# A change to a kernel

A Trainium2 kernel in Tile. Each change is traced through the code before it is run; then its result is given, and at the end why.

## The inputs

From the reference program:

~~~python
D_MODEL = 1024
BATCH = 1
SEQ = 2048
DEPTH = 1
CTX_LEN = 256
GRID_W = 64
CHUNK = 128
ROWS_PER_CHUNK = CHUNK // GRID_W
GM_HEADS = 8
GM_HEAD_DIM = 128
GM_WIDTH = GM_HEADS * GM_HEAD_DIM
SSD_HEADS = 16
SSD_HEAD_DIM = 64
SSD_WIDTH = SSD_HEADS * SSD_HEAD_DIM
SSD_STATE = 128
SSD_GROUPS = 2
SSD_HPG = SSD_HEADS // SSD_GROUPS
SSD_CONV = 5
SSD_CHUNK = 128
CONV_CH = SSD_WIDTH + 2 * SSD_GROUPS * SSD_STATE
SSD_IN_WIDTH = SSD_WIDTH + CONV_CH + 2 * SSD_HEADS
MIX_WIDTH = GM_WIDTH + SSD_WIDTH
IN_WIDTH = 2 * GM_WIDTH + SSD_IN_WIDTH
FFN_HIDDEN = -(-8 * D_MODEL // (3 * 256)) * 256
N_MOD = 6
EPS = 1e-6
kernel_name = "hybrid_gmlp_ssd_dit_block"
_first_inputs = setup_inputs
_narrow_inputs = setup_inputs
~~~

The reference program's inputs, by name, type and shape:

~~~text
x: float32 [1, 2048, 1024]
c: float32 [1, 1024]
ctx: float32 [1, 256, 1024]
c_ctx: float32 [1024]
w_ada: float32 [1, 1024, 6144]
b_ada: float32 [1, 6144]
norm1_w: float32 [1, 1024]
w_in: float32 [1, 1024, 4640]
gm_norm_w: float32 [1, 1024]
gm_ws: float32 [1, 8, 128, 128]
gm_bs: float32 [1, 8, 128]
conv_w: float32 [1, 5, 1536]
conv_b: float32 [1, 1536]
ssd_A_log: float32 [1, 2, 16]
ssd_dt_bias: float32 [1, 2, 16]
ssd_D: float32 [1, 16]
ssd_norm_w: float32 [1, 1024]
w_out: float32 [1, 2048, 1024]
norm2_w: float32 [1, 1024]
ffn_w13: float32 [1, 1024, 5632]
ffn_w2: float32 [1, 2816, 1024]
final_norm_w: float32 [1024]
~~~

## The kernel

This version passes the check below. Parts that the changes do not touch are left out, as marked.

~~~python
from contextlib import ExitStack
import concourse.bass as bass
import concourse.tile as tile
from concourse import bass_utils, mybir
from concourse._compat import with_exitstack
F32 = mybir.dt.float32
F32R = mybir.dt.float32r
I32 = mybir.dt.int32
AF = mybir.ActivationFunctionType
ALU = mybir.AluOpType
PSUM = bass.MemoryType.PSUM
P = 128
D = 1024
KT = D // P
SEQ = 2048
CTX = 256
NCH = SEQ // P
NCC = CTX // P
TB = 512
# ... lines 20 to 36 stand in the diff
HID = 2816
NJ = HID // P
EPS = 1e-6
GELU_C = 0.7978845608028654
GELU_A = 0.044715
U_XBC = 0
# ... lines 43 to 46 left out
U_F = U_O + 16
# ... lines 48 to 61 left out
C_ID = 512
C_N = 640
R_X = 0
R_B = 512
R_C = 640
R_WF = 768
# ... lines 68 to 74 stand in the diff
    keep = ctx.enter_context(tc.tile_pool(name="keep", bufs=1))
# ... lines 76 to 82 stand in the diff
    pss = ctx.enter_context(tc.tile_pool(name="pss", bufs=4, space=PSUM))
# ... lines 84 to 93 stand in the diff
        return sp.tile([P, 64], F32, name="sml", tag="sml")
    def mmp():
        return psm.tile([P, TB], F32, name="mmp", tag="mmp")
    def smp():
# ... lines 98 to 105 stand in the diff
    fscr = [tc.dram_tile([1, 4 * 32 * P], F32, name=f"fscr{i}") for i in range(4)]
    hscr = [tc.dram_tile([P, D], F32, name=f"hscr{i}") for i in range(NCH)]
    zscr = [tc.dram_tile([P, D], F32, name=f"zscr{i}") for i in range(NCH)]
    mscr = [tc.dram_tile([P, SEQ], F32, name=f"mscr{i}") for i in range(8)]
    gmscr = [tc.dram_tile([P, SEQ], F32, name=f"gmscr{i}") for i in range(8)]
    sscr = [tc.dram_tile([D, TB], F32, name=f"sscr{i}") for i in range(4)]
    rscr = [tc.dram_tile([1, TB], F32, name=f"rscr{i}") for i in range(4)]
    r2scr = [tc.dram_tile([1, TB], F32, name=f"r2scr{i}") for i in range(4)]
    x2scr = [tc.dram_tile([P, SEQ], F32, name=f"x2scr{i}") for i in range(8)]
    vec = keep.tile([P, V_N], F32, name="vec")
    DMA.dma_start(vec, vecs)
    cc_sb = keep.tile([P, KT, 2], F32, name="cc_sb")
    DMA.dma_start(cc_sb, cc)
    ident = keep.tile([P, P], F32, name="ident")
    DMA.dma_start(ident, csts[:, C_ID:C_ID + P])
    ones = keep.tile([P, P], F32, name="ones")
    V.memset(ones, 1.0)
    eps_t = keep.tile([P, 1], F32, name="eps_t")
    V.memset(eps_t, EPS)
    m_sb = keep.tile([P, 48, 2], F32, name="m_sb")
    a1 = keep.tile([P, KT, 2], F32, name="a1")
    a2 = keep.tile([P, KT], F32, name="a2")
    sc_t = keep.tile([P, KT, 2], F32, name="sc_t")
    S.activation(sc_t, cc_sb, AF.Tanh, scale=0.5)
    V.scalar_tensor_tensor(out=sc_t, in0=sc_t, scalar=1.0, in1=cc_sb, op0=ALU.add, op1=ALU.mult)
# ... lines 131 to 144 left out
        V.tensor_tensor(out=m_sb[:, 0:16, :], in0=pt[:, :32].rearrange("p (a b) -> p a b", b=2),
                        in1=bc(vec[:, V_BADA:V_BADA + 16].rearrange("p (a o) -> p a o", o=1), 2), op=ALU.add)
# ... lines 147 to 163 left out
        V.tensor_tensor(out=m_sb[:, 16:48, 0], in0=mr[:, :, 0], in1=mr[:, :, 1], op=ALU.add)
        V.tensor_tensor(out=m_sb[:, 16:48, 0], in0=m_sb[:, 16:48, 0], in1=vec[:, V_BADA + 16:V_BADA + 48], op=ALU.add)
        V.scalar_tensor_tensor(out=a2, in0=m_sb[:, 32:40, 0], scalar=1.0, in1=vec[:, V_N2:V_N2 + 8], op0=ALU.add, op1=ALU.mult)
# ... lines 167 to 171 left out
    for _ in range(2):
        for j0 in range(0, NJ, JG):
# ... lines 174 to 187 left out
    def load_unit(u):
        eng = G if u >= U_F else V
        st = ws.tile([P, D], F32, name="ws", tag="ws")
        DMA.dma_start(st, wall[u])
        hi = wp.tile([P, D], F32R, name="whi", tag="whi")
        lo = wp.tile([P, D], F32R, name="wlo", tag="wlo")
        S.copy(hi, st)
        eng.tensor_tensor(out=lo, in0=st, in1=hi.bitcast(F32), op=ALU.subtract)
# ... lines 196 to 202 left out
    def newton(ms, w):
# ... lines 204 to 206 left out
        V.tensor_scalar(out=yi, in0=ms.bitcast(I32), scalar1=1, scalar2=None, op0=ALU.arith_shift_right)
        V.tensor_scalar(out=yi, in0=yi, scalar1=-1, scalar2=0x5F3759DF, op0=ALU.mult, op1=ALU.add)
        for _ in range(3):
            V.tensor_tensor(out=a, in0=y, in1=y, op=ALU.mult)
            V.scalar_tensor_tensor(out=a, in0=a, scalar=-0.5, in1=ms, op0=ALU.mult, op1=ALU.mult)
            V.scalar_tensor_tensor(out=y, in0=a, scalar=1.5, in1=y, op0=ALU.add, op1=ALU.mult)
        return y
    def rstd_of(ps, n, mk):
        rb, t = mk(), mk()
        S.activation(rb[:, :n], ps[:, :n], AF.Ln, scale=1.0 / D, bias=eps_t)
        S.activation(rb[:, :n], rb[:, :n], AF.Exp, scale=-0.5)
        V.scalar_tensor_tensor(out=t[:, :n], in0=rb[:, :n], scalar=-0.5 / D, in1=rb[:, :n], op0=ALU.mult, op1=ALU.mult)
        V.scalar_tensor_tensor(out=t[:, :n], in0=ps[:, :n], scalar=EPS * D, in1=t[:, :n], op0=ALU.add, op1=ALU.mult)
        V.scalar_tensor_tensor(out=rb[:, :n], in0=t[:, :n], scalar=1.5, in1=rb[:, :n], op0=ALU.add, op1=ALU.mult)
        return rb
    def rstd_bcast(xs, n, mk):
        ps = smp()
        for k in range(KT):
            sq = mk()
            S.activation(sq[:, :n], xs[k][:, :n], AF.Square)
            PE.matmul(ps[:, :n], lhsT=ones, rhs=sq[:, :n], start=(k == 0), stop=(k == KT - 1))
        return rstd_of(ps, n, mk)
    def sq_acc(acc, x, mk):
        sq = mk()
        S.activation(sq[:, :TB], x, AF.Square)
        if acc is None:
            return sq
        G.tensor_tensor(out=acc[:, :TB], in0=acc[:, :TB], in1=sq[:, :TB], op=ALU.add)
# ... lines 235 to 242 stand in the diff
        acc = None
        for k in range(KT):
            t = mk()
            DMA.dma_start(t[:, :TB], xT[k * P:(k + 1) * P, tb * TB:(tb + 1) * TB])
            acc = sq_acc(acc, t[:, :TB], mk)
            yield
        rstd_store(acc, rscr[tb], mk)
        yield
    def load_rb(src, mk):
# ... lines 252 to 263 stand in the diff
            t = xin()
            DMA.dma_start(t[:, :TB], xT[k * P:(k + 1) * P, tb * TB:(tb + 1) * TB])
            h = actt()
# ... lines 267 to 285 stand in the diff
        in1=bc(vec[:, V_N1:V_N1 + 8].rearrange("p (a o) -> p a o", o=1), 2), op0=ALU.add, op1=ALU.mult)
    cw = cst.tile([P, 12, 6], F32, name="cw")
    V.tensor_scalar(out=cw[:, :, 0:5], in0=vec[:, V_CW:V_CW + 60].rearrange("p (a b) -> p a b", b=5),
                    scalar1=0.5, scalar2=None, op0=ALU.mult)
    V.tensor_scalar(out=cw[:, :, 5], in0=vec[:, V_CB:V_CB + 12], scalar1=0.5, scalar2=None, op0=ALU.mult)
    masks = cst.tile([P, C_ID], F32, name="masks")
    DMA.dma_start(masks, csts[:, 0:C_ID])
    row = cst.tile([P, 80], F32, name="row")
    DMA.dma_start(row, rows.broadcast_to([P, 80]))
    WDN = (KT - 1) * 32 + P
    wd_hi = cst.tile([P, WDN], F32R, name="wd_hi")
    wd_lo = cst.tile([P, WDN], F32R, name="wd_lo")
    wd = ws.tile([P, D], F32, name="ws", tag="ws")[:, :WDN]
    G.memset(wd[:, KT * 32:], 0.0)
    DMA.dma_start(wd[:, :KT * 32], wdt)
    S.copy(wd_hi, wd)
    V.tensor_tensor(out=wd_lo, in0=wd, in1=wd_hi.bitcast(F32), op=ALU.subtract)
    negA = cst.tile([P, 32], F32, name="negA")
    S.activation(negA, row[:, 32:64], AF.Exp)
    V.tensor_scalar(out=negA, in0=negA, scalar1=-1.0, scalar2=None, op0=ALU.mult)
    NT = NCH + NCC
# ... lines 307 to 310 left out
    ddt = cst.tile([P, NT, 32], F32, name="ddt")
    tot = cst.tile([P, NT, 32], F32, name="tot")
    halo = cst.tile([P, 12, 2], F32, name="halo")
    def dt_block(c0, stat):
        nch = sum(n for n, _ in stat) // P
        ps = smp()
        i = 0
        for n, xs in stat:
# ... lines 319 to 329 left out
        V.tensor_tensor(out=v3(r), in0=v3(ps), in1=row[:, 0:32].rearrange("p (o b) -> p o b", o=1).broadcast_to([P, nch, 32]), op=ALU.add)
# ... lines 331 to 334 left out
        V.scalar_tensor_tensor(out=dt, in0=v3(r), scalar=0.0, in1=v3(e), op0=ALU.max, op1=ALU.add)
        a = r
        V.tensor_tensor(out=v3(a), in0=dt, in1=negA.rearrange("p (o b) -> p o b", o=1).broadcast_to([P, nch, 32]), op=ALU.mult)
# ... lines 338 to 343 left out
        cs = slice(c0, c0 + nch)
        V.tensor_copy(acs[:, cs, :], v3(pi))
        V.tensor_scalar(out=nacs[:, cs, :], in0=acs[:, cs, 16:32], scalar1=-1.0, scalar2=None, op0=ALU.mult)
        for q in range(2):
            pq = smp()
            c4 = c0 + q * 4
            PE.transpose(out=pq[:, :P], in_=acs[:, c4:c4 + 4, :].rearrange("p a b -> p (a b)"), identity=ident)
            t = tma()
            S.copy(t[:, :P], pq[:, :P])
            DMA.dma_start(fscr[c4 // 4].rearrange("o (r x) -> (o r) x", x=P), t[:, :P])
        S.activation(eac[:, cs, :], v3(pi), AF.Exp)
        S.activation(ddt[:, cs, :], v3(px), AF.Exp)
        V.tensor_tensor(out=ddt[:, cs, :], in0=ddt[:, cs, :], in1=dt, op=ALU.mult)
        S.activation(tot[:, cs, :], v3(pt), AF.Exp)
    def conv(raw, ch, n):
        acc = tma()
        S.activation(acc[:, :n], raw[:, 0:n], AF.Identity, scale=cw[:, ch, 0:1], bias=cw[:, ch, 5:6])
        for j in range(1, 5):
            V.scalar_tensor_tensor(out=acc[:, :n], in0=raw[:, j:j + n], scalar=cw[:, ch, j:j + 1], in1=acc[:, :n],
                                   op0=ALU.mult, op1=ALU.add)
        th = tma()
        S.activation(th[:, :n], acc[:, :n], AF.Tanh)
        V.scalar_tensor_tensor(out=acc[:, :n], in0=th[:, :n], scalar=1.0, in1=acc[:, :n], op0=ALU.add, op1=ALU.mult)
        return acc
    def to_tok(o, n, q, ch):
# ... lines 369 to 377 stand in the diff
                      t[:, :n].rearrange("p (c x) -> p c x", x=P))
# ... lines 379 to 390 stand in the diff
                if ch < 10:
                    to_tok(o, TB, q, ch)
                if ch in (8, 9):
                    bt[j] = o
                if ch >= 10:
                    g = ch - 10
# ... lines 397 to 406 stand in the diff
                                        in1=masks[:, m:m + P].rearrange("p (o x) -> p o x", o=1).broadcast_to([P, 4, P]), op=ALU.mult)
# ... lines 408 to 414 stand in the diff
            rc = None
            if hc is not None:
                psc = mmp()
                cs = slice(256, 258) if ch >= 10 else slice(0, 258)
                mm3(psc[:, cs], [(hi[:, k * P:(k + 1) * P], lo[:, k * P:(k + 1) * P], hc[k][:, 0, cs], hc[k][:, 1, cs]) for k in range(KT)])
                S.copy(raws[0][:, 0:2], psc[:, 256:258])
                if ch < 10:
                    rc = tmp()
                    S.copy(rc[:, 2:258], psc[:, 0:256])
                    G.memset(rc[:, 0:2], 0.0)
                    G.memset(rc[:, 258:260], 0.0)
            else:
                G.memset(raws[0][:, 0:2], 0.0)
            for j in range(2):
                ps = mmp()
                mm3(ps, [(hi[:, k * P:(k + 1) * P], lo[:, k * P:(k + 1) * P], hs[j][k][:, 0, :], hs[j][k][:, 1, :]) for k in range(KT)])
                S.copy(raws[j][:, 2:514], ps)
                if j == 0:
                    G.tensor_copy(raws[1][:, 0:2], raws[0][:, 512:514])
                    if blk == 1:
                        G.tensor_copy(halo[:, ch, :], raws[0][:, 2:4])
                else:
                    G.tensor_copy(raws[0][:, 514:516], raws[1][:, 2:4])
                    if blk == 1:
                        G.memset(raws[1][:, 514:516], 0.0)
# ... lines 440 to 449 stand in the diff
        V.scalar_tensor_tensor(out=s[:, :TB], in0=s[:, :TB], scalar=1.0, in1=ps, op0=ALU.add, op1=ALU.mult)
        S.activation(s[:, :TB], s[:, :TB], AF.Tanh, scale=GELU_C)
        V.scalar_tensor_tensor(out=s[:, :TB], in0=s[:, :TB], scalar=1.0, in1=ps, op0=ALU.add, op1=ALU.mult)
        return s
    def stat_terms(hs, c, us, off):
        j, cc_ = divmod(c, 4)
        cs = slice(cc_ * P, (cc_ + 1) * P)
        r = []
        for k in range(KT):
            hi, lo = us[k // 2]
            fs = slice((k % 2) * TB, (k % 2 + 1) * TB)
            r.append((hs[j][k][:, 0, cs], hs[j][k][:, 1, cs], hi[:, fs], lo[:, fs]))
        return r
    def proj_u(blk, hs):
        for h0 in range(0, 8, 2):
            us = [unit(U_U + h0), unit(U_U + h0 + 1)]
            for j in range(2):
                ts_ = slice((blk * 2 + j) * TB, (blk * 2 + j + 1) * TB)
                for i, (hi, lo) in enumerate(us):
                    m = tmp()
                    DMA.dma_start(m[:, :TB], mscr[h0 + i][:, ts_])
                    ps = mmp()
                    mm3(ps, [(hi[:, k * P:(k + 1) * P], lo[:, k * P:(k + 1) * P], hs[j][k][:, 0, :], hs[j][k][:, 1, :]) for k in range(KT)])
# ... lines 473 to 476 left out
    def proj_v(blk, hs):
        def mixing(hh, j, vh):
            ts_ = slice((blk * 2 + j) * TB, (blk * 2 + j + 1) * TB)
            for h in range(4):
                hd = hh * 4 + h
                gw = sp.tile([P, 2, P], F32, name="gw", tag="gw", bufs=2)
                DMA.dma_start(gw[:, 0, :], gmw[:, hd * P:(hd + 1) * P])
                DMA.dma_start(gw[:, 1, :], gmb[:, hd * P:(hd + 1) * P].broadcast_to([P, P]))
                ps = smp()
                for c in range(4):
                    PE.matmul(ps[:, c * P:(c + 1) * P], lhsT=vh[c][:, h * P:(h + 1) * P], rhs=gw[:, 0, :], start=True, stop=True)
                m = tmp()
                V.scalar_tensor_tensor(out=m[:, :TB].rearrange("p (c x) -> p c x", x=P), in0=ps.rearrange("p (c x) -> p c x", x=P),
                                       scalar=vec[:, V_GN + hd:V_GN + hd + 1], in1=gw[:, 1:2, :].broadcast_to([P, 4, P]),
                                       op0=ALU.mult, op1=ALU.add)
                DMA.dma_start(mscr[hd][:, ts_], m[:, :TB])
        prev = None
        for hh in range(2):
            us = [unit(U_V + hh * 4 + i) for i in range(4)]
            for j in range(2):
                vh = []
                for c in range(4):
                    ps = mmp()
                    mm3(ps, stat_terms(hs, j * 4 + c, us, 0))
                    v = gelu2(ps, xin)
                    sq = tmp()
                    ms = sml()[:, :4]
                    for h in range(4):
                        S.activation(sq[:, h * P:(h + 1) * P], v[:, h * P:(h + 1) * P], AF.Square, accum_out=ms[:, h:h + 1])
                    V.tensor_scalar(out=ms, in0=ms, scalar1=1.0 / P, scalar2=4 * EPS, op0=ALU.mult, op1=ALU.add)
                    r = newton(ms, 4)
                    G.tensor_tensor(out=v[:, :TB].rearrange("p (a b) -> p a b", b=P), in0=v[:, :TB].rearrange("p (a b) -> p a b", b=P),
                                    in1=bc(r.rearrange("p (a o) -> p a o", o=1), P), op=ALU.mult)
                    vh.append(v)
                    if c == 1 and prev is not None:
# ... lines 512 to 519 stand in the diff
            us = [unit(U_Z + g * 4 + i) for i in range(4)]
            for c in range(8):
                ps = mmp()
                mm3(ps, stat_terms(hs, c, us, 0))
                t = tmp()
                S.activation(t[:, :TB], ps, AF.Tanh, scale=0.5)
                V.scalar_tensor_tensor(out=t[:, :TB], in0=t[:, :TB], scalar=1.0, in1=ps, op0=ALU.add, op1=ALU.mult)
                DMA.dma_start(zscr[blk * 8 + c][:, g * TB:(g + 1) * TB], t[:, :TB])
                yield
    def state_in(rc, g, ci, d):
        xd = tma()
        o = d * 16 + g * 8
        G.tensor_tensor(out=xd[:, :TB].rearrange("p (a b) -> p a b", b=HD),
# ... lines 533 to 540 stand in the diff
        if h is None:
            hn = pool.tile([P, TB], F32, name=f"h{d}{g}", tag=f"h{d}{g}")
            V.tensor_copy(hn, ps)
            return hn
        o = d * 16 + g * 8
        t = tma()
        G.tensor_tensor(out=t[:, :TB].rearrange("p (a b) -> p a b", b=HD), in0=h.rearrange("p (a b) -> p a b", b=HD),
                        in1=bc(tot[:, ci, o:o + 8].rearrange("p (a o) -> p a o", o=1), HD), op=ALU.mult)
        V.tensor_tensor(out=h, in0=t[:, :TB], in1=ps, op=ALU.add)
        return h
    hst = {}
    def load_rec(pool, ci, g, full):
        rc = pool.tile([P, R_N], F32, name="rec_sb", tag="rec_sb")
        w = R_N if full else R_C
        DMA.dma_start(rc[:, :w], rec[ci // 4][g][ci % 4][:, :w])
        return rc
    def ssd_ctx(rp, hp):
        for g in range(2):
            c0, c1 = load_rec(rp, 16, g, False), load_rec(rp, 17, g, False)
            for d, order in ((0, ((16, c0), (17, c1))), (1, ((17, c1), (16, c0)))):
                h = None
                for ci, rc in order:
                    h = state_step(hp, rc, g, ci, d, h)
                hst[(d, g)] = h
                yield
    def ssd_bwd(rp, hp, chunks):
        for c in chunks:
            for g in range(2):
                DMA.dma_start(hscr[c][:, g * TB:(g + 1) * TB], hst[(1, g)])
                if c > 0:
# ... lines 571 to 579 stand in the diff
            fb, bb = tma()[:, :TB], tma()[:, :TB]
            o = ((c % 4) * 32 + h0) * P
            DMA.dma_start(fb, fscr[c // 4][:, o:o + TB].broadcast_to([P, TB]))
            DMA.dma_start(bb, fscr[c // 4][:, o + 16 * P:o + 16 * P + TB].broadcast_to([P, TB]))
            A = tma()[:, :TB]
            for e in range(4):
                es = slice(e * P, (e + 1) * P)
                h = h0 + e
                S.activation(bb[:, es], bb[:, es], AF.Identity, bias=nacs[:, c, h:h + 1])
                V.scalar_tensor_tensor(out=fb[:, es], in0=fb[:, es], scalar=acs[:, c, h:h + 1], in1=bb[:, es], op0=ALU.subtract, op1=ALU.min)
                S.activation(A[:, es], rc[:, R_WF:R_WF + P], AF.Copy, scale=dt_sb[:, c, h:h + 1])
                V.scalar_tensor_tensor(out=A[:, es], in0=rc[:, R_WB:R_WB + P], scalar=dt_sb[:, c, 16 + h:17 + h], in1=A[:, es], op0=ALU.mult, op1=ALU.add)
            S.activation(fb, fb, AF.Exp)
# ... lines 593 to 657 stand in the diff
            t = xin()
            if half == 0:
                DMA.dma_start(t[:, :TB], gmscr[k][:, tb * TB:(tb + 1) * TB])
                sn = 0.5
            else:
                DMA.dma_start(t[:, :TB], sscr[tb][k * P:(k + 1) * P, :])
                sn = vec[:, V_SN + k:V_SN + k + 1]
            a = actt()
            S.activation(a[:, 0, :], t[:, :TB], AF.Copy, scale=sn)
            V.scalar_tensor_tensor(out=a[:, 1, :], in0=t[:, :TB], scalar=sn, in1=a[:, 0, :].bitcast(F32), op0=ALU.mult, op1=ALU.subtract)
            hj.append(a)
        return hj
    def out_half(blk, half, hs):
        acc = [None, None]
        for m0 in range(0, 8, 2):
            us = [unit(U_O + half * 8 + m0), unit(U_O + half * 8 + m0 + 1)]
            for j in range(2):
                ts_ = slice((blk * 2 + j) * TB, (blk * 2 + j + 1) * TB)
                for i, (hi, lo) in enumerate(us):
                    m = m0 + i
                    ps = mmp()
                    mm3(ps, [(hi[:, k * P:(k + 1) * P], lo[:, k * P:(k + 1) * P], hs[j][k][:, 0, :], hs[j][k][:, 1, :]) for k in range(KT)])
                    t = tmp()
# ... lines 681 to 688 left out
    def early(gen, total, lead, fn, box):
        for i in range(total):
            if i == total - lead:
                box.extend(fn())
            if next(gen, 0) is StopIteration:
                break
            yield
        yield from gen
    def run(*gens):
# ... lines 698 to 700 left out
        while len(done) < len(live):
            for i, l in enumerate(live):
                if i in done:
                    continue
                l[2] += l[1] if main[0] is not None else 1
                while l[2] >= 1:
                    l[2] -= 1
                    try:
                        next(l[0])
                    except StopIteration:
                        done.add(i)
                        break
    def chain(*gens):
        for g in gens:
            yield from g
# ... lines 716 to 739 stand in the diff
    run((chain(proj_v(1, hs), proj_u(1, hs), early(proj_z(1, hs), 16, LEAD, lambda: [load_h1(j, load_rb(rscr[j], tmp)) for j in range(2)], h0)), 1),
        (chain(ssd_ctx(rp, hp), ssd_bwd(rp, hp, range(15, 7, -1)), stats_x(0, tma), stats_x(1, tma), ada_rest(tma)), 1.4))
    hs = h0
    for _ in xbc(0, hs, None):
        pass
    dt_block(0, stat(hs))
    m1, m0, s0, s1, h2 = [], [], [], [], []
    run((chain(proj_z(0, hs), proj_v(0, hs), early(proj_u(0, hs), 16, 6, lambda: [load_mix(2, 0), load_mix(3, 0)], m1),
# ... lines 748 to 754 stand in the diff
        for k in range(KT):
            t = xin()
            DMA.dma_start(t[:, :TB], x2scr[k][:, tb * TB:(tb + 1) * TB])
            h = actt()
            modulate(t, rb, h, 0, TB, a2[:, k:k + 1], m_sb[:, 24 + k, 0:1])
            hj.append(h)
        return hj
# ... lines 762 to 767 stand in the diff
        acts = []
        for jj in range(j0, j0 + n):
            ug = unit(U_F + 3 * jj)
            uu = unit(U_F + 3 * jj + 1)
            for j in range(2):
                pg, pu = mmp(), mmp()
                for ps, (hi, lo) in ((pg, ug), (pu, uu)):
                    mm3(ps, [(hi[:, k * P:(k + 1) * P], lo[:, k * P:(k + 1) * P], hs[j][k][:, 0, :], hs[j][k][:, 1, :]) for k in range(KT)])
                t = tmp()[:, :TB]
                S.activation(t, pg, AF.Silu)
                V.tensor_tensor(out=t, in0=t, in1=pu, op=ALU.mult)
                a = a2p.tile([P, 2, TB], F32R, name="act2", tag="act2")
                S.copy(a[:, 0, :], t)
                V.tensor_tensor(out=a[:, 1, :], in0=t, in1=a[:, 0, :].bitcast(F32), op=ALU.subtract)
                acts.append(a)
        return acts
    def ffn2(j0, n, acts, x2, by_tb=False):
        us = [unit(U_F + 3 * (j0 + i) + 2) for i in range(n)]
        for m, j in ([(m, j) for j in range(2) for m in range(8)] if by_tb else [(m, j) for m in range(8) for j in range(2)]):
            ms_ = slice(m * P, (m + 1) * P)
            ps = smp()
            mm3(ps, [(us[i][0][:, ms_], us[i][1][:, ms_], acts[2 * i + j][:, 0, :], acts[2 * i + j][:, 1, :]) for i in range(n)])
# ... lines 790 to 824 stand in the diff
                for _ in ffn2(*prev, x2):
# ... lines 826 to 832 stand in the diff
    def col(a):
        return np.ascontiguousarray(a.reshape(-1, P).T)
    def stat_units(w):
        k, n = w.shape
        return w.reshape(KT, P, n // P, P).transpose(2, 1, 0, 3).reshape(n // P, P, KT * P)
    def move_units(w):
        return w.reshape(4, 2, P, 2, TB).transpose(3, 0, 2, 1, 4).reshape(8, P, 2 * TB)
# ... lines 840 to 843 left out
    f = np.empty((NJ, 3, P, D), w2.dtype)
    f[:, 0] = stat_units(w13[:, :HID])
    f[:, 1] = stat_units(w13[:, HID:])
    f[:, 2] = w2.reshape(NJ, P, D)
    wall = np.concatenate([
        stat_units(w_in[:, 3072:4608]), stat_units(w_in[:, 0:1024]), move_units(w_in[:, 1024:2048]),
        move_units(w_in[:, 2048:3072]), stat_units(wo[:D]), stat_units(wo[D:]), f.reshape(3 * NJ, P, D)])
    vecs = np.concatenate([
        col(g["b_ada"][0]), col(g["norm1_w"][0]), col(g["norm2_w"][0]), col(g["final_norm_w"]), col(g["ssd_norm_w"][0]),
        col(g["gm_norm_w"][0]), col(g["conv_b"][0]),
        g["conv_w"][0].reshape(5, 12, P).transpose(2, 1, 0).reshape(P, 60)], axis=1)
    rows = np.concatenate([g["ssd_dt_bias"][0].reshape(-1), g["ssd_A_log"][0].reshape(-1), g["ssd_D"][0]])[None]
    i = np.arange(P)
    cs = np.zeros((P, C_N), np.float32)
    cs[:, C_LE:C_LE + P] = i[:, None] <= i[None]
    cs[:, C_GT:C_GT + P] = i[:, None] > i[None]
    cs[:, C_GE:C_GE + P] = i[:, None] >= i[None]
# ... lines 861 to 867 stand in the diff
        "wad2": g["w_ada"][0][:, 2048:].T.reshape(32, P, D), "vecs": vecs, "rows": rows, "gmb": g["gm_bs"][0].reshape(1, -1), "wall": wall,
        "wdt": w_in[:, 4608:].reshape(KT, P, 32).transpose(1, 0, 2).reshape(P, KT * 32),
        "gmw": g["gm_ws"][0].transpose(2, 0, 1).reshape(P, D), "csts": cs,
    }
    return {k: np.ascontiguousarray(v) for k, v in out.items()}
def kernel(**inputs):
    import numpy as _np
    import concourse.bacc as _bacc
    from concourse.bass_utils import run_bass_kernel_spmd as _run
# ... lines 877 to 879 left out
    for name, a in lay.items():
        arrays[f"in_{name}_dram"] = a
        args.append(nc.dram_tensor(f"in_{name}_dram", a.shape, mybir.dt.from_np(a.dtype), kind="ExternalInput").ap())
    args.append(nc.dram_tensor("out_0_dram", (D, SEQ), F32, kind="ExternalOutput").ap())
    with tile.TileContext(nc) as tc:
        kernel_body(tc, *args)
    r = _run(nc, [arrays], core_ids=[0])
    return _np.ascontiguousarray(r.results[0]["out_0_dram"].T)[None]
~~~

## The check

Each version is built for the chip and then run in the instruction-level simulator with its race detector on. The run must end, and the outputs must be finite and agree with the reference within bounds. A version can fail by a data race, a semaphore race, a deadlock, NaN or inf, wrong values, a read of memory that it has not written, or a refusal by the build. The simulator fills memory that was never written with NaN and refuses most reads of bytes that still belong to an earlier tile. Tile gives a tile its slot at its first write; tiles of one tag take their slots in the order in which the code first writes them, while other ready work may be reordered; a deadlock over slots is found when the kernel is built. The race detector takes semaphore waits and drains, with what follows from them, as order. Queue order serves between TensorE's matmuls and transposes, except in the row-tile case below; on another engine it does not order a compute instruction's write after an earlier compute instruction's read, whatever the distance. It also counts as data races, when nothing orders them, two engines on one PSUM bank and 32-partition quadrant, reads included; two matmuls from different row tiles of one tiling mode into one bank and quadrant; and two Pool instructions in which different Q7 cores both read or both write the same 16 partitions, the cores being counted from each operand's start partition. A wait on an engine's compute instruction covers its earlier compute instructions. Most reads of SBUF or PSUM bytes last written under another tensor's name are refused, padding included.

## Change 1, to the kernel above

~~~diff
--- before.py
+++ after.py
@@ -20,17 +20,13 @@
 BLK = 1024
 NH = 16
 HD = 64
-NTMP = 6
-NTMA = 9
+NTMF = 6
+NTMA = 13
+NREC = 3
 NX = 8
 PRE = 3
 NWP = 6
 SIDE = 2.35
-L_T = 30
-L_G = 30
-L_S = 30
-L_V = 30
-L_X = 30
 NA2 = 5
 JG = 2
 XBC_ORDER = (8, 10, 9, 11, 0, 1, 2, 3, 4, 5, 6, 7)
@@ -68,7 +64,7 @@
 R_WB = 896
 R_N = 1024
 @with_exitstack
-def kernel_body(ctx: ExitStack, tc: tile.TileContext, xT, ctxT, cc, crow, wad1, wad2, vecs, rows,
+def kernel_body(ctx: ExitStack, tc: tile.TileContext, xT, ctxp, cc, crow, wad1, wad2, vecs, rows,
                              gmb, wall, wdt, gmw, csts, outT, dbg=None):
     nc = tc.nc
     V, S, G, PE, DMA = nc.vector, nc.scalar, nc.gpsimd, nc.tensor, nc.sync
@@ -76,7 +72,6 @@
     wp = ctx.enter_context(tc.tile_pool(name="wp", bufs=NWP))
     ws = ctx.enter_context(tc.tile_pool(name="ws", bufs=2))
     ap_ = ctx.enter_context(tc.tile_pool(name="act", bufs=16))
-    tp = ctx.enter_context(tc.tile_pool(name="tmp", bufs=NTMP))
     xi = ctx.enter_context(tc.tile_pool(name="xin", bufs=NX))
     sp = ctx.enter_context(tc.tile_pool(name="sml", bufs=8))
     psm = ctx.enter_context(tc.tile_pool(name="psm", bufs=4, space=PSUM))
@@ -84,10 +79,9 @@
     mix = ctx.enter_context(ExitStack())
     cst = mix.enter_context(tc.tile_pool(name="cst", bufs=1))
     tpa = mix.enter_context(tc.tile_pool(name="tmpa", bufs=NTMA))
-    def tmp(nm="t"):
-        return tp.tile([P, 520], F32, name="tmp", tag="tmp")
-    def tma(nm="t"):
+    def tma():
         return tpa.tile([P, 520], F32, name="tma", tag="tma")
+    tmp = tma
     def xin():
         return xi.tile([P, 520], F32, name="xin", tag="xin")
     def sml():
@@ -98,8 +92,6 @@
         return pss.tile([P, TB], F32, name="smp", tag="smp")
     def actt():
         return ap_.tile([P, 2, TB], F32R, name="actt", tag="actt")
-    def late(n):
-        return tc.high_priority(offset=-n)
     def bc(ap, n):
         return ap.broadcast_to(list(ap.shape[:-1]) + [n])
     rec = [[tc.dram_tile([4 if i < 4 else 2, P, R_N], F32, name=f"rec{i}{g}") for g in range(2)] for i in range(5)]
@@ -235,8 +227,7 @@
         return acc
     def rstd_store(acc, dst, mk):
         ps = smp()
-        with late(L_S):
-            PE.matmul(ps, lhsT=ones, rhs=acc[:, :TB], start=True, stop=True)
+        PE.matmul(ps, lhsT=ones, rhs=acc[:, :TB], start=True, stop=True)
         rb = rstd_of(ps, TB, mk)
         DMA.dma_start(dst, rb[0:1, :TB])
     def stats_x(tb, mk):
@@ -252,12 +243,12 @@
         rb = mk()
         DMA.dma_start(rb[:, :TB], src.broadcast_to([P, TB]))
         return rb
-    def modulate(xt, rb, dst, col, n, a, sh):
+    def modulate(xt, rb, dst, col, n, a, sh, eng=None):
         s = slice(col, col + n)
-        V.scalar_tensor_tensor(out=xt[:, s], in0=xt[:, s], scalar=a, in1=rb[:, s], op0=ALU.mult, op1=ALU.mult)
-        S.activation(dst[:, 0, s], xt[:, s], AF.Identity, bias=sh)
-        V.scalar_tensor_tensor(out=dst[:, 1, s], in0=xt[:, s], scalar=sh, in1=dst[:, 0, s].bitcast(F32),
-                               op0=ALU.add, op1=ALU.subtract)
+        G.tensor_tensor(out=xt[:, s], in0=xt[:, s], in1=rb[:, s], op=ALU.mult)
+        S.activation(xt[:, s], xt[:, s], AF.Identity, scale=a, bias=sh)
+        S.copy(dst[:, 0, s], xt[:, s])
+        (eng or V).tensor_tensor(out=dst[:, 1, s], in0=xt[:, s], in1=dst[:, 0, s].bitcast(F32), op=ALU.subtract)
     def load_h1(tb, rb):
         hs = []
         for k in range(KT):
@@ -267,19 +258,34 @@
             modulate(t, rb, h, 0, TB, a1[:, k, 0:1], m_sb[:, k, 0:1])
             hs.append(h)
         return hs
-    xc = []
-    for k in range(KT):
-        t = tma()
-        DMA.dma_start(t[:, :CTX], ctxT[k * P:(k + 1) * P, :])
-        DMA.dma_start(t[:, CTX:CTX + 2], xT[k * P:(k + 1) * P, BLK - 2:BLK])
-        xc.append(t)
-    rbc = rstd_bcast(xc, 258, tmp)
-    x2b = []
+    def sum_sq(xs, n):
+        acc = None
+        for x in xs:
+            sq = tma()
+            S.activation(sq[:, :n], x, AF.Square)
+            if acc is not None:
+                V.tensor_tensor(out=acc[:, :n], in0=acc[:, :n], in1=sq[:, :n], op=ALU.add)
+            else:
+                acc = sq
+        ps = smp()
+        PE.matmul(ps[:, :n], lhsT=ones, rhs=acc[:, :n], start=True, stop=True)
+        return rstd_of(ps, n, tma)
+    NX2 = CTX + 2
+    xcs = []
+    for i in range(KT // 2):
+        t = wp.tile([P, D], F32R, name="wlo", tag="wlo").bitcast(F32)
+        DMA.dma_start(t[:, :2 * NX2], ctxp[i])
+        xcs += [t[:, 0:NX2], t[:, NX2:2 * NX2]]
+    x2s = []
     for k in range(KT):
         t = xin()
         DMA.dma_start(t[:, :TB], xT[k * P:(k + 1) * P, 2 * TB:3 * TB])
-        x2b.append(t)
-    rb2 = rstd_bcast(x2b, TB, tmp)
+        x2s.append(t[:, :TB])
+    rb2 = sum_sq(x2s, TB)
+    rbc = sum_sq(xcs, NX2)
+    for xs, rb, n in ((x2s, rb2, TB), (xcs, rbc, NX2)):
+        for x in xs:
+            V.tensor_tensor(out=x, in0=x, in1=rb[:, :n], op=ALU.mult)
     ada_first()
     V.scalar_tensor_tensor(
         out=a1, in0=m_sb[:, 8:16, :], scalar=1.0,
@@ -369,9 +375,8 @@
         g, coff = (ch // 4, R_X + (ch % 4) * P) if ch < 8 else (ch - 8, R_B)
         nt = n // P
         ps = smp()
-        with late(L_X):
-            for c in range(nt):
-                PE.transpose(out=ps[:, c * P:(c + 1) * P], in_=o[:, c * P:(c + 1) * P], identity=ident)
+        for c in range(nt):
+            PE.transpose(out=ps[:, c * P:(c + 1) * P], in_=o[:, c * P:(c + 1) * P], identity=ident)
         t = tma()
         S.copy(t[:, :n], ps[:, :n])
         DMA.dma_start(rec[q][g][:, :, coff:coff + P].rearrange("c p x -> p c x"),
@@ -379,12 +384,12 @@
     def xbc(blk, hs, hc):
         tb0 = blk * 2
         bt = {}
-        def finish(ch, raws, rc):
-            if rc is not None:
-                o = conv(rc, ch, 256)
-                to_tok(o, 256, 4, ch)
+        def convs(ch, raws, rc):
+            return (conv(rc, ch, 256) if rc is not None else None), [conv(raws[j], ch, TB) for j in range(2)]
+        def finish(ch, oc, os):
+            if oc is not None:
+                to_tok(oc, 256, 4, ch)
                 yield
-            os = [conv(raws[j], ch, TB) for j in range(2)]
             for j in range(2):
                 o = os[j]
                 q = tb0 + j
@@ -397,10 +402,9 @@
                     DMA.dma_start(rec[q][g][:, :, R_C:R_C + P].rearrange("c p x -> p c x"),
                                   o[:, :TB].rearrange("p (c x) -> p c x", x=P))
                     ps = smp()
-                    with late(L_X):
-                        for c in range(4):
-                            cs = slice(c * P, (c + 1) * P)
-                            PE.matmul(ps[:, cs], lhsT=bt[j][:, cs], rhs=o[:, cs], start=True, stop=True)
+                    for c in range(4):
+                        cs = slice(c * P, (c + 1) * P)
+                        PE.matmul(ps[:, cs], lhsT=bt[j][:, cs], rhs=o[:, cs], start=True, stop=True)
                     for roff, m in ((R_WF, C_LE), (R_WB, C_GE)):
                         t = tma()
                         V.tensor_tensor(out=t[:, :TB].rearrange("p (c x) -> p c x", x=P), in0=ps.rearrange("p (c x) -> p c x", x=P),
@@ -408,7 +412,7 @@
                         DMA.dma_start(rec[q][g][:, :, roff:roff + P].rearrange("c p x -> p c x"),
                                       t[:, :TB].rearrange("p (c x) -> p c x", x=P))
                 yield
-        prev = None
+        s1 = s2 = None
         for ch in XBC_ORDER:
             hi, lo = unit(U_XBC + ch)
             raws = [xin() for _ in range(2)]
@@ -440,10 +444,14 @@
                     else:
                         G.tensor_copy(raws[1][:, 514:516], halo[:, ch, :])
                 yield
-            if prev is not None:
-                yield from finish(*prev)
-            prev = (ch, raws, rc)
-        yield from finish(*prev)
+            if s2 is not None:
+                yield from finish(*s2)
+                s2 = None
+            if s1 is not None:
+                s2 = (s1[0],) + convs(*s1)
+            s1 = (ch, raws, rc)
+        yield from finish(*s2)
+        yield from finish(s1[0], *convs(*s1))
     def gelu2(ps, mk):
         s = mk()
         S.activation(s[:, :TB], ps, AF.Square, scale=GELU_A ** 0.5)
@@ -512,8 +520,7 @@
                         mixing(*prev)
                     yield
                 prev = (hh, j, vh)
-        with late(L_V):
-            mixing(*prev)
+        mixing(*prev)
         yield
     def proj_z(blk, hs):
         for g in range(2):
@@ -533,8 +540,7 @@
                         in0=rc[:, R_X:R_X + TB].rearrange("p (a b) -> p a b", b=HD),
                         in1=bc(ddt[:, ci, o:o + 8].rearrange("p (a o) -> p a o", o=1), HD), op=ALU.mult)
         ps = smp()
-        with late(L_G):
-            PE.matmul(ps, lhsT=rc[:, R_B:R_B + P], rhs=xd[:, :TB], start=True, stop=True)
+        PE.matmul(ps, lhsT=rc[:, R_B:R_B + P], rhs=xd[:, :TB], start=True, stop=True)
         return ps
     def state_step(pool, rc, g, ci, d, h):
         ps = state_in(rc, g, ci, d)
@@ -571,9 +577,12 @@
                     rc = load_rec(rp, c, g, False)
                     hst[(1, g)] = state_step(hp, rc, g, c, 1, hst[(1, g)])
                 yield
-    def ssd_g(rp, c, g):
-        rc = load_rec(rp, c, g, True)
-        b3 = lambda t: t.rearrange("p (a b) -> p a b", b=P)
+    h3 = lambda t: t.rearrange("p (a b) -> p a b", b=HD)
+    hv = lambda ap: bc(ap.rearrange("p (a o) -> p a o", o=1), HD)
+    def y_load(rp, c, g):
+        return {"rc": load_rec(rp, c, g, True)}
+    def y_seg(st, c, g):
+        rc = st["rc"]
         Gt = []
         for q in range(2):
             h0 = g * 8 + q * 4
@@ -593,65 +602,86 @@
             G.tensor_tensor(out=A, in0=A, in1=fb, op=ALU.mult)
             Gt.append(A)
             yield
-        return rc, Gt
-    def ssd_yg(hp, c, g, rc, Gt, ms):
-        gs = slice(g * TB, (g + 1) * TB)
-        h3 = lambda t: t.rearrange("p (a b) -> p a b", b=HD)
-        hv = lambda ap: bc(ap.rearrange("p (a o) -> p a o", o=1), HD)
+        st["G"] = Gt
+        if c < NCH - 1:
+            xd = tma()[:, :TB]
+            G.tensor_tensor(out=h3(xd), in0=h3(rc[:, R_X:R_X + TB]), in1=hv(ddt[:, c, g * 8:g * 8 + 8]), op=ALU.mult)
+            st["xd"] = xd
         hb = tma()[:, :TB]
-        DMA.dma_start(hb, hscr[c][:, gs])
+        DMA.dma_start(hb, hscr[c][:, g * TB:(g + 1) * TB])
+        st["hb"] = hb
+        yield
+    def y_out(st, c, g, ms):
+        rc, Gt, hb = st["rc"], st["G"], st["hb"]
+        h = hst[(0, g)]
         py, pf, pb = smp(), smp(), smp()
-        with late(L_G):
-            PE.matmul(pf, lhsT=rc[:, R_C:R_C + P], rhs=hst[(0, g)], start=True, stop=True)
-            PE.matmul(pb, lhsT=rc[:, R_C:R_C + P], rhs=hb, start=True, stop=True)
+        PE.matmul(pf, lhsT=rc[:, R_C:R_C + P], rhs=h, start=True, stop=True)
+        PE.matmul(pb, lhsT=rc[:, R_C:R_C + P], rhs=hb, start=True, stop=True)
+        for e in range(8):
+            PE.matmul(py[:, e * HD:(e + 1) * HD], lhsT=Gt[e // 4][:, (e % 4) * P:(e % 4 + 1) * P],
+                      rhs=rc[:, R_X + e * HD:R_X + (e + 1) * HD], start=True, stop=True)
         ya, yb = tma()[:, :TB], hb
         V.tensor_tensor(out=h3(ya), in0=h3(pf), in1=hv(eac[:, c, g * 8:g * 8 + 8]), op=ALU.mult)
         V.tensor_tensor(out=h3(yb), in0=h3(pb), in1=hv(eac[:, c, 16 + g * 8:16 + g * 8 + 8]), op=ALU.mult)
         yield
-        for e in range(8):
-          with late(L_G):
-            PE.matmul(py[:, e * HD:(e + 1) * HD], lhsT=Gt[e // 4][:, (e % 4) * P:(e % 4 + 1) * P],
-                      rhs=rc[:, R_X + e * HD:R_X + (e + 1) * HD], start=True, stop=True)
         if c < NCH - 1:
-            hst[(0, g)] = state_step(hp, rc, g, c, 0, hst[(0, g)])
+            pS = smp()
+            PE.matmul(pS, lhsT=rc[:, R_B:R_B + P], rhs=st["xd"], start=True, stop=True)
+            G.tensor_tensor(out=h3(h), in0=h3(h), in1=hv(tot[:, c, g * 8:g * 8 + 8]), op=ALU.mult)
+            V.tensor_tensor(out=h, in0=h, in1=pS, op=ALU.add)
+        G.tensor_tensor(out=ya, in0=ya, in1=yb, op=ALU.add)
+        V.tensor_tensor(out=ya, in0=ya, in1=py, op=ALU.add)
+        G.tensor_tensor(out=h3(yb), in0=h3(rc[:, R_X:R_X + TB]), in1=hv(row[:, 64 + g * 8:64 + g * 8 + 8]), op=ALU.mult)
+        G.tensor_tensor(out=ya, in0=ya, in1=yb, op=ALU.add)
         yield
-        G.tensor_tensor(out=ya, in0=ya, in1=yb, op=ALU.add)
-        G.tensor_tensor(out=h3(yb), in0=h3(rc[:, R_X:R_X + TB]), in1=hv(row[:, 64 + g * 8:64 + g * 8 + 8]), op=ALU.mult)
-        V.tensor_tensor(out=ya, in0=ya, in1=py, op=ALU.add)
-        G.tensor_tensor(out=ya, in0=ya, in1=yb, op=ALU.add)
         zt = tma()[:, :TB]
-        DMA.dma_start(zt, zscr[c][:, gs])
+        DMA.dma_start(zt, zscr[c][:, g * TB:(g + 1) * TB])
         G.tensor_tensor(out=ya, in0=ya, in1=zt, op=ALU.mult)
         S.activation(zt, ya, AF.Square, accum_out=ms[:, g:g + 1])
         yield
         return ya
-    def ssd_fin(c, ys, ms):
+    def y_norm(ys, ms):
         V.tensor_scalar(out=ms, in0=ms, scalar1=1.0 / TB, scalar2=4 * EPS, op0=ALU.mult, op1=ALU.add)
         r = newton(ms, 2)
         for g in range(2):
             S.activation(ys[g], ys[g], AF.Copy, scale=r[:, g:g + 1])
+        yield
+    def y_store(ys, c):
+        for g in range(2):
             ps = smp()
             for i in range(4):
-              with late(L_T):
                 PE.transpose(out=ps[:, i * P:(i + 1) * P], in_=ys[g][:, i * P:(i + 1) * P], identity=ident)
             t = tma()[:, :TB]
             S.copy(t, ps)
             DMA.dma_start(sscr[c // 4][g * TB:(g + 1) * TB, (c % 4) * P:(c % 4 + 1) * P].rearrange("(i p) t -> p i t", p=P),
                           t.rearrange("p (i t) -> p i t", t=P))
             yield
-    def ssd_y(rp, hp, chunks):
-        nxt = yield from ssd_g(rp, chunks[0], 0)
-        for c in chunks:
-            ms = sml()[:, :2]
-            ys = []
-            for g in range(2):
-                rc, Gt = nxt
-                c2, g2 = (c, 1) if g == 0 else (c + 1, 0)
-                if c2 <= chunks[-1]:
-                    nxt = yield from ssd_g(rp, c2, g2)
-                y = yield from ssd_yg(hp, c, g, rc, Gt, ms)
-                ys.append(y)
-            yield from ssd_fin(c, ys, ms)
+    def ssd_y(rp):
+        its = [(c, g) for c in range(NCH) for g in range(2)]
+        st = {}
+        st[0] = y_load(rp, *its[0])
+        yield from y_seg(st[0], *its[0])
+        st[1] = y_load(rp, *its[1])
+        ys, ms, norm, store = [], None, None, None
+        for i, (c, g) in enumerate(its):
+            if i + 1 < len(its):
+                yield from y_seg(st[i + 1], *its[i + 1])
+            if norm is not None:
+                yield from y_norm(*norm[:2])
+                norm, store = None, (norm[0], norm[2])
+            if g == 0:
+                ys, ms = [], sml()[:, :2]
+            y = yield from y_out(st.pop(i), c, g, ms)
+            ys.append(y)
+            if i + 2 < len(its):
+                st[i + 2] = y_load(rp, *its[i + 2])
+            if store is not None and g == 0:
+                yield from y_store(*store)
+                store = None
+            if g == 1:
+                norm = (ys, ms, c)
+        yield from y_norm(*norm[:2])
+        yield from y_store(norm[0], norm[2])
     def load_mix(tb, half):
         hj = []
         for k in range(KT):
@@ -716,24 +746,37 @@
     cctx = ExitStack()
     cp = cctx.enter_context(tc.tile_pool(name="ctxp", bufs=1))
     hc = [cp.tile([P, 2, 258], F32R, name=f"hc{k}") for k in range(KT)]
-    for k in range(KT):
-        modulate(xc[k], rbc, hc[k], 0, 256, a1[:, k, 1:2], m_sb[:, k, 1:2])
-        modulate(xc[k], rbc, hc[k], 256, 2, a1[:, k, 0:1], m_sb[:, k, 0:1])
-    hs = [[]]
+    hs = [[], []]
+    def put(x, dst, n, a, sh):
+        G.tensor_scalar(out=x, in0=x, scalar1=a, scalar2=sh, op0=ALU.mult, op1=ALU.add)
+        S.copy(dst[:, 0, n], x)
+        V.tensor_tensor(out=dst[:, 1, n], in0=x, in1=dst[:, 0, n].bitcast(F32), op=ALU.subtract)
     for k in range(KT):
         h = actt()
-        modulate(x2b[k], rb2, h, 0, TB, a1[:, k, 0:1], m_sb[:, k, 0:1])
+        put(x2s[k], h, slice(0, TB), a1[:, k, 0:1], m_sb[:, k, 0:1])
         hs[0].append(h)
-    for _ in stats_x(3, tmp):
-        pass
-    hs.append(load_h1(3, load_rb(rscr[3], tmp)))
+    for k in range(KT):
+        put(xcs[k][:, 0:CTX], hc[k], slice(0, CTX), a1[:, k, 1:2], m_sb[:, k, 1:2])
+        put(xcs[k][:, CTX:NX2], hc[k], slice(CTX, NX2), a1[:, k, 0:1], m_sb[:, k, 0:1])
+    x3s = []
+    for k in range(0, KT, 2):
+        t = wp.tile([P, D], F32R, name="whi", tag="whi").bitcast(F32)
+        for i in range(2):
+            DMA.dma_start(t[:, i * TB:(i + 1) * TB], xT[(k + i) * P:(k + i + 1) * P, 3 * TB:4 * TB])
+            x3s.append(t[:, i * TB:(i + 1) * TB])
+    rb3 = sum_sq(x3s, TB)
+    for k in range(KT):
+        h = actt()
+        V.tensor_tensor(out=x3s[k], in0=x3s[k], in1=rb3[:, :TB], op=ALU.mult)
+        put(x3s[k], h, slice(0, TB), a1[:, k, 0:1], m_sb[:, k, 0:1])
+        hs[1].append(h)
     for _ in xbc(1, hs, hc):
         pass
     def stat(hs_):
         return [(TB, [(h[:, 0, :], h[:, 1, :]) for h in hj]) for hj in hs_]
     dt_block(8, stat(hs) + [(CTX, [(h[:, 0, 0:CTX], h[:, 1, 0:CTX]) for h in hc])])
     cctx.close()
-    rp = mix.enter_context(tc.tile_pool(name="recp", bufs=2))
+    rp = mix.enter_context(tc.tile_pool(name="recp", bufs=NREC))
     hp = mix.enter_context(tc.tile_pool(name="hp", bufs=1))
     LEAD = 8
     h0 = []
@@ -748,7 +791,7 @@
                early(out_half(1, 0, m1), 16, 4, lambda: [load_mix(0, 0), load_mix(1, 0)], m0),
                early(out_half(0, 0, m0), 16, 4, lambda: [load_mix(0, 1), load_mix(1, 1)], s0),
                early(out_half(0, 1, s0), 16, 2, lambda: [load_mix(2, 1), load_mix(3, 1)], s1)), 1),
-        (chain(ssd_bwd(rp, hp, range(7, -1, -1)), ssd_y(rp, hp, range(NCH))), SIDE))
+        (chain(ssd_bwd(rp, hp, range(7, -1, -1)), ssd_y(rp)), SIDE))
     def prep_h2(tb):
         rb = load_rb(r2scr[tb], tmp)
         hj = []
@@ -762,6 +805,9 @@
     for _ in early(out_half(1, 1, s1), 16, 4, lambda: [prep_h2(0), prep_h2(1)], h2):
         pass
     mix.close()
+    tpf = ctx.enter_context(tc.tile_pool(name="tmpf", bufs=NTMF, reuse_waits="tile"))
+    def tmp():
+        return tpf.tile([P, TB], F32, name="tmf", tag="tmf")
     xp = ctx.enter_context(tc.tile_pool(name="x2p", bufs=16, reuse_waits="tile"))
     a2p = ctx.enter_context(tc.tile_pool(name="act2", bufs=NA2, reuse_waits="tile"))
     def ffn1(j0, n, hs):
@@ -790,35 +836,43 @@
             V.scalar_tensor_tensor(out=x2[j][m], in0=ps, scalar=m_sb[:, 40 + m, 0:1], in1=x2[j][m], op0=ALU.mult, op1=ALU.add)
             if by_tb and m == 7:
                 yield
-    def final(blk, j, xj, on_pe):
+    def final(blk, j, xj):
         ts_ = slice((blk * 2 + j) * TB, (blk * 2 + j + 1) * TB)
-        if on_pe:
+        if blk == 1:
             rb = rstd_bcast(xj, TB, tmp)
         else:
             acc = None
             for k in range(KT):
                 acc = sq_acc(acc, xj[k], tmp)
+            yield
             ps = smp()
-            with late(L_S):
-                PE.matmul(ps, lhsT=ones, rhs=acc[:, :TB], start=True, stop=True)
+            PE.matmul(ps, lhsT=ones, rhs=acc[:, :TB], start=True, stop=True)
             rb = rstd_of(ps, TB, tmp)
         for k in range(KT):
             V.scalar_tensor_tensor(out=xj[k], in0=xj[k], scalar=vec[:, V_FN + k:V_FN + k + 1], in1=rb[:, :TB], op0=ALU.mult, op1=ALU.mult)
             DMA.dma_start(outT[k * P:(k + 1) * P, ts_], xj[k])
-    for blk in range(2):
-        hs = h2
-        x2 = []
+    def load_x2(blk):
+        r = []
         for j in range(2):
-            ts_ = slice((blk * 2 + j) * TB, (blk * 2 + j + 1) * TB)
             xj = []
             for k in range(KT):
                 t = xp.tile([P, TB], F32, name="x2", tag="x2")
-                DMA.dma_start(t, x2scr[k][:, ts_])
+                DMA.dma_start(t, x2scr[k][:, (blk * 2 + j) * TB:(blk * 2 + j + 1) * TB])
                 xj.append(t)
-            x2.append(xj)
+            r.append(xj)
+        return r
+    fins = []
+    for blk in range(2):
+        hs = h2
         prev = None
         for j0 in range(0, NJ, JG):
             acts = ffn1(j0, JG, hs)
+            for f in fins:
+                for _ in f:
+                    pass
+            fins = []
+            if j0 == 0:
+                x2 = load_x2(blk)
             if blk == 0 and j0 + JG >= NJ:
                 h2 = [prep_h2(2), prep_h2(3)]
             if prev is not None:
@@ -826,7 +880,9 @@
                     pass
             prev = (j0, JG, acts)
         for j, _ in enumerate(ffn2(*prev, x2, by_tb=True)):
-            final(blk, j, x2[j], blk == 1)
+            f = final(blk, j, x2[j])
+            next(f, None)
+            fins.append(f)
 def _layout(inputs):
     import numpy as np
     g = {k: np.asarray(v) for k, v in inputs.items()}
@@ -861,7 +917,8 @@
     cs[:, C_LT:C_LT + P] = i[:, None] < i[None]
     cs[:, C_ID:C_ID + P] = np.eye(P)
     out = {
-        "xT": g["x"][0].T, "ctxT": g["ctx"][0].T,
+        "xT": g["x"][0].T,
+        "ctxp": np.concatenate([g["ctx"][0].T, g["x"][0].T[:, BLK - 2:BLK]], axis=1).reshape(4, 2, P, CTX + 2).transpose(0, 2, 1, 3).reshape(4, P, 2 * (CTX + 2)),
         "cc": np.stack([g["c"][0].reshape(KT, P).T, g["c_ctx"].reshape(KT, P).T], axis=-1),
         "crow": g["c"],
         "wad1": g["w_ada"][0][:, :2048].reshape(4, 2, P, 4, TB).transpose(3, 0, 2, 1, 4).reshape(16, P, D),
~~~

### Trace

Step 1. Hunks in order.
- Constants: NTMP 6 and NTMA 9 become NTMA 13 and NTMF 6, NREC is 3, the L_* constants go, SIDE stays 2.35.
- Argument ctxT becomes ctxp.
- Pool "tmp" goes and `tmp = tma` takes its place; `late` goes.
- `modulate` moves work to G and S.
- The start-up statistics use `sum_sq`, four "wlo" tiles and eight xin tiles.
- `to_tok`, `xbc`: no priorities, convolutions issued one channel earlier.
- `ssd_g`, `ssd_yg`, `ssd_fin` become `y_load`, `y_seg`, `y_out`, `y_norm`, `y_store`.
- Start-up modulation goes through `put`, with "whi" tiles for block 3.
- recp has 3 buffers; the FFN phase gets pool tmpf; `final` becomes a generator; x2 loads move after the first ffn1.
- `_layout` packs ctxp.

Step 2. ctxp shape. [1024, 258] is reshaped to (4, 2, P, 258), transposed to (4, P, 2, 258), then (4, P, 516). The load fills `t[:, :2 * NX2]`, 516 columns, and k = 2i and 2i+1 get columns 0:258 and 258:516. Columns 256:258 hold x at BLK-2, the same data as before. Indices agree.

Step 3. wp tiles as fp32 scratch. Four "wlo" tiles of 4 KiB hold 516 of 1024 columns, four "whi" tiles hold two 512-column slices each. NWP is 6 per tag. The readers end in `put`, before xbc's units. ada_first's body is left out. Nothing printed reads the unwritten columns.

Step 4. `put` arithmetic. x was already multiplied by rstd; G applies x*a+sh with [P,1] SBUF operands, S rounds to F32R, V subtracts. All operands are in SBUF, so Pool's ban on PSUM is respected. In `y_out` Pool takes h, tot, ya, yb, rc, row, zt, all SBUF; `pS`, `py`, `pf`, `pb` are read by V, one PSUM input each. Legal.

Step 5. Space. In the mix phase fifteen 2080-byte scratch tiles become thirteen, and recp grows by one 4096-byte tile: 4096 - 4160 = -64 bytes. The ctxp phase shrinks. The FFN phase has 6 x 2048 against 6 x 2080. No growth.

Step 6. xbc order. Channels run 8, 10, 9, 11. `finish(8)` sets bt before `finish(10)` reads it, since finishes stay in order. The live tma count is at most about bt 2, s2's 3, two rc and some transients, under 13. After the last trip s2 is drained, then s1. Clean.

Step 7. tma in ssd_y. At the end of y_seg(i+1): Gt, xd and hb for i (4), the same for i+1 (4), the normalised pair (2), so 10. y_out adds ya: 11. Could the main generator's scratch, perhaps two accumulators plus t and sq, close a slot cycle? The Gt tiles of i are released by the `py` matmuls, which need PSUM slots (pf, pb, py are three of four) and no further tma tile. These can run while a tma write waits, so no cycle follows from the printed lines. rec: y_load for i+2 comes after y_out(i), so three live tiles in three buffers.

Step 8. DRAM order. Tile derives dependencies from the order in which the code issues accesses, so a read of sscr issued before its write is not held back for it. Does the side generator still write sscr before `load_mix(2, 1), load_mix(3, 1)` read it? Side steps must be counted.
Old ssd per (c, g): 2 yields in ssd_g, 3 in ssd_yg; per chunk 10 + 2 from ssd_fin = 12; 16 x 12 = 192. `ssd_bwd` over 8 chunks yields 16. Total 208.
New: y_seg yields 2 + 1 = 3, y_out 3, y_norm 1, y_store 2. Per chunk 6 + 6 + 1 + 2 = 15; 16 x 15 = 240. Total 256.

Step 9. Main steps. proj_z 2 x 8 = 16. proj_v 2 x 2 x 4 + 1 = 17. Then proj_u, out_half(1,0), out_half(0,0), each passed to `early` with total 16: 48. Sum 81. In `early(out_half(0, 1, s0), 16, 2, ...)` the loads are issued at i = 14, so 95 main steps have passed. The printed loop adds l[1] = 2.35 per round: floor(95 x 2.35) = 223 side steps. Old: 223 > 208, all stores issued. New: 223 < 256, so 33 steps remain. The setup lines of `run` (698 to 700) are left out; the loop as printed gives this count, and neither generator waits for the other.

Step 10. Which chunks are missing. Of the 223 steps, 16 are ssd_bwd, leaving 207. The store of chunk c ends at iteration i = 2c + 2: 3 + 6(i+1) + (c+1) + 2(c+1). For c = 12, i = 26: 3 + 162 + 13 + 26 = 204, issued. For c = 13, i = 28: 3 + 174 + 14 + 28 = 219, not issued, and its second-last yield is at 218, also beyond 207. So `sscr[3]` has only columns 0:128 (chunk 12) when `DMA.dma_start(t[:, :TB], sscr[tb][k * P:(k + 1) * P, :])` with tb = 3 takes all 512. Columns 128:512 have no writer yet. The later stores are merely ordered behind this read.

Step 11. The earlier load, `load_mix(0, 1), load_mix(1, 1)`, is issued after 65 + 12 = 77 main steps: floor(180.95) = 180, less 16 is 164. Chunk 7, i = 16, needs 3 + 102 + 8 + 16 = 129. That one holds. Half 0 reads gmscr from proj_u, in the main chain itself. zscr for block 0 is written by proj_z in main steps 1 to 16, about 37 side steps, with ssd_y begun at side step 16. The first zscr read comes in y_out(0), after y_seg(0) 3, y_seg(1) 3 and two y_out yields, at side step about 25, main step 10 or 11. For c = 0, g = 0 proj_z has issued c = 0 of g 0 by then. For c = 0, g = 1 the read is about side step 31, main step 13 or 14; proj_z's g = 1, c = 0 is main step 9. Chunk c, g = 1 is written at step 9 + c and read more slowly, so it holds.

Step 12. FFN tail. For block 0 `final` stops at its yield with one accumulator per j, two of six tmf slots; the fins run before `load_x2(1)`. For block 1 `next(f, None)` runs to the end. No fault.

Step 13. Weighing. The certain fault on every schedule is the read of sscr[3] columns 128:512 before anything writes them: the side generator grew from 208 to 256 steps while SIDE stayed 2.35. Slot deadlock is possible only through unseen lines. The unwritten bytes would show as NaN if not refused at the read itself. The forecast is a read of memory never written, with NaN as its nearest alternative label.

Verdict before the run: it reads memory that it has not written, or goes out of bounds (chance of passing: 12 in 100).

### Result

The version produced NaN or inf.

~~~text
NonfiniteError: sscr3_152 has 49152 nan elements, 75%
~~~

## Trying a fix

Steps 8 to 10 found this fault. `sscr3_152` is `sscr[3]`; 49152 elements at 75% make a 65536-element read, one 128 by 512 slice of `load_mix(3, 1)`. Columns 128:512 are 128 x 384 = 49152, the chunks 13 to 15 that 223 side steps leave unissued. The load needs all 256 steps within 95 rounds.

~~~diff
--- before.py
+++ after.py
@@ -27,5 +27,5 @@
 PRE = 3
 NWP = 6
-SIDE = 2.35
+SIDE = 2.75
 NA2 = 5
 JG = 2
~~~

At 2.75, 95 rounds give 261 side steps and the 256th falls in round 94, so every `sscr[3]` store precedes the load. The faster side reads zscr for chunk c, g = 1, at step 31 + 15c: round 12 for chunk 0, after its write in main step 9, and later chunks gain margin. Space is unchanged. The new interleaving of shared tma tiles, or a race that the NaN hid, remains the risk, though no slot cycle is visible. Chance of passing: 80 in 100.

The patched version passed the check.

The pass confirms the count: with all 256 side steps issued first, the loads of `sscr[3]` follow its stores. It does not show the behaviour on a chip, where nothing was run. The patch cures the fault by pacing; the margin is five steps, and more yields would need a recount. "31 + 15c" is three too high for chunk 15, read at step 253; its zscr was written in the earlier `run`.

## Why change 1 failed

Tile orders accesses as the code issues them, so a read issued before its write is not held back for it. In the kernel before the change, the side chain's 208 steps fell within the 223 that `run` allows, so every store preceded the load; only that count protected it. The NaN comes from the simulator's stated fill of memory that was never written. On a chip the load would fetch whatever the DRAM held, so harm follows there too (not run).

The trace in hindsight. The forecast of failure and its cause were right; the kind was not. Step 13 expected a read of memory never written, and the message reports NaN found in the data, which that step named as its nearest alternative. Steps 8 to 10 decided it and hold. Two side remarks are false. Step 1 says that the convolutions in `xbc` are issued one channel earlier, but `convs` for a channel still runs on the next channel's trip, as before, and it is the rest of `finish` that moved one channel later. Step 7 speaks of three live rec tiles, but `y_load` for i+2 is issued after the last use of tile i in `y_out`, so in issue order only two are live at once and the third buffer lets the load run ahead. Neither touches the verdict. The results agree with the pacing that step 9 took from the printed `run` loop, although the setup lines of `run` are left out. The yields of `proj_u` and `out_half` are left out too: the 16 steps for each come from the totals passed to `early` and from the printed loops, so the count for the patch rests on them as well. Step 7's slot doubt is settled for the build: the version was built and ran, and the patched version passes. No second fault showed.

To carry over. When a change adds yields to a generator that is paced against another by a fixed ratio, recount both sides at every load in one of scratch that the other writes, since issue order alone sets whether the store comes first.
